# A change to a kernel

A Trainium2 kernel in Tile. Each change is traced through the code before it is run; then its result is given, and at the end why.

## The inputs

From the reference program:

~~~python
D_MODEL = 1024
BATCH = 1
SEQ = 512
DEPTH = 2
GRID_W = 64
CTX_LEN = 256
N_MIXERS = 4
EPS = 1e-6
F32 = jnp.float32
ML_HEADS = 4
ML_DK = 256
ML_DV = 512
ML_QK = ML_HEADS * ML_DK
ML_INNER = ML_HEADS * ML_DV
ML_CHUNK = 64
ML_SPLITS = (ML_QK, 2 * ML_QK, 2 * ML_QK + ML_INNER, 2 * ML_QK + 2 * ML_INNER, 2 * ML_QK + 3 * ML_INNER)
ML_PROJ = 2 * ML_QK + 3 * ML_INNER + 4 * ML_HEADS
AT_HEADS = 16
AT_KV_HEADS = 4
AT_GROUP = AT_HEADS // AT_KV_HEADS
AT_HEAD_DIM = 64
AT_WINDOW = 128
AT_BLOCK = 128
AT_Q = AT_HEADS * AT_HEAD_DIM
AT_KV = AT_KV_HEADS * AT_HEAD_DIM
AT_SPLITS = (AT_Q, AT_Q + AT_KV, AT_Q + 2 * AT_KV)
AT_PROJ = 2 * AT_Q + 2 * AT_KV
ROPE_BASE = 10000.0
SC_WIDTH = D_MODEL
SC_KSIZE = 3
SC_PROJ = 4 * SC_WIDTH
HG_EXPAND = 128
HG_HEADS = D_MODEL // HG_EXPAND
HG_FDIM = HG_HEADS * HG_EXPAND
HG_IDIM = D_MODEL
HG_HEAD_I = HG_IDIM // HG_HEADS
HG_CHUNK = 64
HG_SPLITS = (HG_FDIM, 2 * HG_FDIM, 3 * HG_FDIM, 3 * HG_FDIM + HG_IDIM)
def setup_inputs(seed: int = 0) -> dict:
    key = jax.random.key(seed)
    ks = iter(jax.random.split(key, 40))
    def nrm(shape, scale):
        return scale * jax.random.normal(next(ks), shape, F32)
    n_a, n_b, n_c, n_d = (_layers_of(m) for m in range(N_MIXERS))
    d = D_MODEL
    f_bias = jnp.linspace(3.0, 6.0, ML_HEADS, dtype=F32)
    ml_gate_b = jnp.stack([nrm((n_a, ML_HEADS), 0.1), f_bias + nrm((n_a, ML_HEADS), 0.1),
                           nrm((n_a, ML_HEADS), 0.1), f_bias + nrm((n_a, ML_HEADS), 0.1)], axis=1)
    return {
        'x': nrm((BATCH, SEQ, d), 1.0),
        'c': nrm((BATCH, d), 1.0),
        'ctx': nrm((BATCH, CTX_LEN, d), 1.0),
        'c_ctx': nrm((d,), 1.0),
        'ada_w': nrm((DEPTH, d, 3 * d), 0.5 * d ** -0.5),
        'ada_b': nrm((DEPTH, 3 * d), 0.02),
        'norm_g': 1.0 + nrm((DEPTH, d), 0.02),
        'ml_w_in': nrm((n_a, d, ML_PROJ), d ** -0.5),
        'ml_gate_b': ml_gate_b,
        'ml_head_g': 1.0 + nrm((n_a, ML_INNER), 0.02),
        'ml_w_out': nrm((n_a, ML_INNER, d), ML_INNER ** -0.5),
        'at_w_in': nrm((n_b, d, AT_PROJ), d ** -0.5),
        'at_q_g': 1.0 + nrm((n_b, AT_HEAD_DIM), 0.02),
        'at_k_g': 1.0 + nrm((n_b, AT_HEAD_DIM), 0.02),
        'at_sink': nrm((n_b, AT_HEADS), 1.0),
        'at_w_out': nrm((n_b, AT_Q, d), AT_Q ** -0.5),
        'sc_w_in': nrm((n_c, d, SC_PROJ), d ** -0.5),
        'sc_conv_w': nrm((n_c, SC_KSIZE, SC_WIDTH), SC_KSIZE ** -0.5),
        'sc_conv_b': nrm((n_c, SC_WIDTH), 0.02),
        'sc_w_out': nrm((n_c, SC_WIDTH, d), SC_WIDTH ** -0.5),
        'hg_w_in': nrm((n_d, d, HG_PROJ), d ** -0.5),
        'hg_f_b': nrm((n_d, 2, HG_FDIM), 0.1),
        'hg_lb': nrm((n_d, 2, DEPTH, HG_FDIM), 0.1),
        'hg_head_g': 1.0 + nrm((n_d, HG_IDIM), 0.02),
        'hg_w_out': nrm((n_d, HG_IDIM, d), HG_IDIM ** -0.5),
    }
def setup_inputs(seed=0):
    import zlib
    import numpy as np
    out = dict(_drawn_inputs(seed))
    spreads = {}
    factors = {'ada_b': 3.611,
     'norm_g': 8.0,
     'ml_head_g': 8.0,
     'at_q_g': 8.0,
     'at_k_g': 8.0,
     'at_sink': 8.0}
    for name, (base, spread) in spreads.items():
        noise = np.random.default_rng([zlib.crc32(name.encode()), seed]).standard_normal(out[name].shape)
        drawn = base * np.exp(spread * noise) if base else spread * noise
        out[name] = __import__('jax').numpy.asarray(drawn.astype(out[name].dtype))
    for name, factor in factors.items():
        out[name] = (out[name] * factor).astype(out[name].dtype)
    return out
~~~

## The kernel

This version passes the check below. Parts that the changes do not touch are left out, as marked.

~~~python
from contextlib import ExitStack
import concourse.bass as bass
import concourse.tile as tile
from concourse import mybir
from concourse.masks import make_identity
from concourse._compat import with_exitstack
F32 = mybir.dt.float32
F32R = mybir.dt.float32r
BF16 = mybir.dt.bfloat16
I32 = mybir.dt.int32
AF = mybir.ActivationFunctionType
ALU = mybir.AluOpType
AX = mybir.AxisListType
P = 128
D = 1024
KT = D // P
TL = 512
TC = 256
T = TL + TC
EPS = 1e-6
NH0 = 4
MAGIC = 196608.0
CLAMP = 30.0
NEG = -30000.0
BIG = -(2.0**100)
ACTN = 1
RS0 = 1.34 * 2.0**62
PASSES = ((0, 0), (0, 1), (1, 0))
@with_exitstack
def hybrid_kernel(ctx: ExitStack, tc: tile.TileContext, a: dict, out: bass.AP, dbg=None):
    nc = tc.nc
    ve, se, ge, te, sy = nc.vector, nc.scalar, nc.gpsimd, nc.tensor, nc.sync
    dbg = dbg or {}
    sb = ctx.enter_context(tc.tile_pool(name="sb", bufs=1))
    dr = ctx.enter_context(tc.tile_pool(name="dr", bufs=1, space=bass.MemoryType.DRAM))
    sb0 = tc.alloc_tile_pool(name="sb0", bufs=1, reuse_waits="tile")
    ps0 = tc.alloc_tile_pool(name="ps0", bufs=1, space=bass.MemoryType.PSUM, reuse_waits="tile")
    cnt = [0]
    def mk(pool, shape, dt, tag, bufs=1, name=None):
        cnt[0] += 1
        return pool.tile(shape, dt, tag=tag, bufs=bufs, name=f"{name or tag}{cnt[0]}")
    def t_(shape, dt, tag, bufs=1):
        return mk(sb, shape, dt, tag, bufs)
    def t0(shape, dt, tag, bufs=1):
        return mk(sb0, shape, dt, tag, bufs)
    def big(name):
        return mk(ps0, [P, 1024], F32, "big", 3, name)
    def ch(name):
        return mk(ps0, [P, 1024], F32, "ch", 1, name)
    def tmp(n=T, dt=F32):
        return t0([P, n], dt, "tmp", 5)
    def f32(ap):
        return ap.bitcast(F32)
    def copy(eng, dst, src):
        if eng is se:
            se.copy(dst, src)
        else:
            eng.tensor_copy(dst, src)
    def split(src, hi, lo, he=None, le=None):
        copy(he or se, hi, src)
        return (le or ve).tensor_sub(lo, src, f32(hi))
    def tri(dst, src, d, nb):
        sgn = 1 - 2 * d
        ge.affine_select(out=dst, in_=src, pattern=[[0, nb], [sgn, P]], compare_op=ALU.is_ge,
                         fill=NEG, base=0, channel_multiplier=-sgn)
    vga, vgb = t0([P, 3072], F32, "vga"), t0([P, 3072], F32, "vgb")
# ... lines 67 to 73 left out
    def ada0(i):
        st = stage[i % 11]
        sy.dma_start(st, a["ada"][0, i // 2, :, 1 - i % 2])
        return st
    adab = t_([P, 2, 3, KT], F32, "adab")
    sy.dma_start(adab, a["adab"])
    ng = t_([P, 2, KT], F32, "ng")
    sy.dma_start(ng, a["ng"])
    st0 = [ada0(i) for i in range(2)]
    def load_x():
        xs = [t_([P, 4, T], F32, n) for n in ("xa", "xb")]
        for j in range(KT):
            sy.dma_start(xs[j // 4][:, j % 4], a["xin"][:, j])
        return xs, [xs[j // 4][:, j % 4] for j in range(KT)]
    _, x = load_x()
    hg = t_([P, 16], F32, "hg")
    sy.dma_start(hg, a["hg"])
    gb = t_([P, 1], F32, "gb")
    sy.dma_start(gb, a["gb"])
    ones = t0([P, P], F32, "ones")
    ge.memset(ones, 1.0)
    zero = tmp()[:, 0:P]
    ge.memset(zero, 0.0)
    onesr = t_([P, P], F32R, "onesr")
    ve.tensor_copy(onesr, ones)
    zeror = t0([P, P], F32R, "zeror")
    ve.tensor_copy(zeror, zero)
    sel = []
    for d in range(2):
# ... lines 103 to 105 left out
        sel.append(s)
    ident = t_([P, P], F32, "ident")
    make_identity(nc, ident)
    rowt = t0([P, T], F32, "rowt")
    ge.memset(rowt, 1.0)
    modc = t_([P, 2, 3, KT, 2], F32, "modc")
    bp1 = t_([P, 2, KT], F32, "bp1")
    ve.tensor_scalar(bp1, adab[:, :, 1], 1.0, None, op0=ALU.add)
    def load_w(src, le=None, he=None, raw=None):
        if raw is None:
            raw = t_([P, 1024], F32, "wraw", 2)
        sy.dma_start(raw, src)
        hi = t_([P, 1024], F32R, "whi", 3)
        lo = t_([P, 1024], F32R, "wlo", 3)
        split(raw, hi, lo, he, le)
        return [w.rearrange("p (k c) -> p k c", k=4) for w in (hi, lo)]
    def load_unit(arr, le=None):
        return [load_w(arr[hf], le) for hf in range(2)]
    def after(*insts):
        st = ExitStack()
        for i in insts:
            st.enter_context(tc.issue_after(getattr(i, "ins", i)))
        return st
    def mm3(outs, w, ms, first, last):
        for i, (s, m) in enumerate(PASSES):
            for o, mv in zip(outs, ms):
                te.matmul(o, w[s], mv[m], start=first and i == 0, stop=last and i == 2)
    def rsqrt(dst, v, y, w, prev=None):
        if prev is not None:
            with after(prev):
                tbl = se.preload_act_table_set("natural_log_exp_and_others")
            with after(tbl):
                se.activation(y, v, AF.Ln)
        else:
            se.activation(y, v, AF.Ln)
        exp = se.activation(y, y, AF.Exp, scale=-0.5)
        ve.tensor_mul(w, y, y)
        ve.scalar_tensor_tensor(w, w, -0.5, v, ALU.mult, ALU.mult)
        return exp, ve.scalar_tensor_tensor(dst, w, 1.5, y, ALU.add, ALU.mult)
    def dots(layer, part, j, src, c2, vecs=(0, 1), pool=()):
        for v in vecs:
            if v in pool:
                ge.tensor_mul(src, src, c2[:, v])
                se.activation(src, src, AF.Copy, accum_out=modc[:, layer, part, j, v : v + 1])
                continue
            junk = t0([P, 1024], BF16, "junk", 1)
            ve.tensor_tensor_reduce(
                out=junk, in0=src, in1=c2[:, v], scale=1.0, scalar=0.0,
                op0=ALU.mult, op1=ALU.add, accum_out=modc[:, layer, part, j, v : v + 1])
    def mod_fix(layer, part, j, nv=2):
        m = modc[:, layer, part, j, 0:nv]
        if part == 1:
            ve.tensor_scalar(m, m, bp1[:, layer, j : j + 1], ng[:, layer, j : j + 1], op0=ALU.add, op1=ALU.mult)
        else:
            ve.tensor_scalar(m, m, adab[:, layer, part, j : j + 1], None, op0=ALU.add)
    HL = HC = None
    def hparts(k, lat=True, cx=True):
        r = []
        if lat:
            r.append((HL[:, 0, k], HL[:, 1, k]))
        if cx:
            r.append((HC[:, 0, k], HC[:, 1, k]))
        return r
    for v in range(2):
# ... lines 170 to 174 left out
    for js in parts:
        sq = tmp()
        lastsq = se.activation(sq, x[js[0]], AF.Square)
        if len(js) > 1:
            sq1 = tmp()
            se.activation(sq1, x[js[1]], AF.Square)
            lastadd = ge.tensor_add(sq, sq, sq1)
        for l, r in ((0, TL), (TL, T)):
            laststat = te.matmul(pst[:, l:r], ones, sq[:, l:r], start=(js == (0, 1)), stop=(js == (7,)))
    rstd = t0([P, T], F32, "bc0")
    v_ = tmp()
    ve.tensor_scalar(v_, pst[:, 0:T], 1.0 / D, EPS, op0=ALU.mult, op1=ALU.add)
    rstd_exp, rstd_done = rsqrt(rstd, v_, tmp(), tmp(), lastsq)
    HL = t_([P, 2, KT, TL], F32R, "HL")
    HC = t_([P, 2, KT, TC], F32R, "HC")
    wgt = t0([P, 2048], F32R, "s")
    wg = [wgt[:, i * 1024 : (i + 1) * 1024].rearrange("p (k c) -> p k c", k=KT) for i in range(2)]
    raw = t_([P, 1024], F32, "wraw", 2)
    sy.dma_start(raw, a["wg"])
    with after(lastsq, lastadd):
        split(raw, wgt[:, 0:1024], wgt[:, 1024:2048], se, ge)
    acc = [big("pqk") for _ in range(3)]
    pg = ch("pgate")
    for u in range(2):
        with after(laststat):
            te.matmul(acc[2][:, u * TL : (u + 1) * TL], zeror, wgt[:, 0:TL], start=True, stop=False)
    wq = [[None, None], [None, None]]
    for j in range(KT):
        if j % 4 == 0:
            for u in range(2):
                with after(lastsq if u == j == 0 else rstd_exp, lastadd, *([rstd_done] if j else [])):
                    wq[u][j // 4] = load_w(a["w0"][0, u, j // 4], None if j else ge,
                                           raw=t0([P, 1024], F32, "pb") if u and not j else None)
        for i in (2 * j, 2 * j + 1):
            with after(*([xr0] if j else [])):
# ... lines 210 to 214 left out
        for v, (l, r) in enumerate(((0, TL), (TL, T))):
            se.activation(hf[:, l:r], xr[:, l:r], AF.Identity,
                          scale=modc[:, 0, 1, j, v : v + 1], bias=modc[:, 0, 0, j, v : v + 1])
        split(hf[:, 0:TL], HL[:, 0, j], HL[:, 1, j], se, ge if j else ve)
        split(hf[:, TL:T], HC[:, 0, j], HC[:, 1, j], se, ge)
        st, sp = j == 0, j == KT - 1
        mm3((pg[:, 0:TL], pg[:, TL:T]), (wg[0][:, j], wg[1][:, j]), hparts(j), st, sp)
        for u in range(2):
            w = wq[u][j // 4]
            for f in range(2):
                c = slice(f * P, (f + 1) * P)
                mm3([acc[u][:, f * TL : (f + 1) * TL]], (w[0][:, j % 4, c], w[1][:, j % 4, c]), hparts(j, cx=False), st, sp)
                for i, (wi, m) in enumerate(PASSES):
                    te.matmul(acc[2][:, u * TL + f * TC : u * TL + (f + 1) * TC], w[wi][:, j % 4, c], HC[:, m, j],
                              start=False, stop=sp and f == 1 and i == 2)
    qkp = t0([P, 6144], F32R, "qkp")
    qk = qkp.rearrange("p (m f t) -> p m f t", m=4, f=2)
    for u in range(2):
        for f in range(2):
            split(acc[2][:, u * TL + f * TC : u * TL + (f + 1) * TC], qk[:, 2 * u, f, TL:T], qk[:, 2 * u + 1, f, TL:T])
    for f in range(2):
        for u in range(2):
            evac = split(acc[u][:, f * TL : (f + 1) * TL], qk[:, 2 * u, f, 0:TL], qk[:, 2 * u + 1, f, 0:TL])
    negM_d = dr.tile([64, T], F32, name="negM_d")
    mexp_d = dr.tile([64, T], F32, name="mexp_d")
    gcol = t0([P, 6, 8], F32, "gcol")
    ebcol = t0([P, 6, 8], F32, "ebcol")
    def gates(pg):
# ... lines 243 to 247 left out
        ve.tensor_scalar(t2, f, CLAMP, 0.0, op0=ALU.add, op1=ALU.min)
# ... lines 249 to 252 left out
        ve.tensor_scalar(t2, f, MAGIC, MAGIC, op0=ALU.add, op1=ALU.subtract)
        ve.tensor_sub(f, f, t2)
        def scan(dst, src, op):
            for r, (c0, l0) in ((slice(0, 32), (slice(TL, T), slice(0, TL))),
                                (slice(32, 64), (slice(T - 1, TL - 1, -1), slice(TL - 1, None, -1)))):
                ve.tensor_tensor_scan(dst[r, c0], src[r, c0], src[r, c0], 0.0, op0=op, op1=ALU.bypass)
                last = dst[r, T - 1 : T] if r.start == 0 else dst[r, TL : TL + 1]
                ve.tensor_tensor_scan(dst[r, l0], src[r, l0], src[r, l0], last, op0=op, op1=ALU.bypass)
        scan(t3, t2, ALU.add)
        scan(t2, f, ALU.add)
        fa, fb = t3, t2
        ve.tensor_scalar(f, i_, MAGIC, MAGIC, op0=ALU.add, op1=ALU.subtract)
# ... lines 265 to 274 left out
        sy.dma_start(mexp_d, fa)
        for src, dst in ((f, gcol), (i_, ebcol)):
            pt = ch("pgt")
            for b in range(6):
                te.transpose(pt[:, b * 64 : (b + 1) * 64], src[:, b * P : (b + 1) * P], ident[0:64, 0:64])
            p3 = pt[:, 0:384].rearrange("p (b c) -> p b c", b=6)
            for d in range(2):
                gates.last = ve.tensor_copy(dst[:, :, 4 * d : 4 * d + 4], p3[:, :, 32 * d : 32 * d + 4])
    def proj_ft(unit, f, name):
        pb = big(name)
        for k in range(KT):
            hi, lo = unit[k // 4]
            c = slice(f * P, (f + 1) * P)
            mm3((pb[:, 0:TL], pb[:, TL:T]), (hi[:, k % 4, c], lo[:, k % 4, c]), hparts(k), k == 0, k == KT - 1)
        return pb
    def q_k(h):
        qkp = t0([P, 6144], F32R, "qkp")
        v = qkp.rearrange("p (m f t) -> p m f t", m=4, f=2)
        for u in range(2):
            unit = load_unit(a["w0"][h, u])
            for f in range(2):
                pb = proj_ft(unit, f, "pqk")
                split(pb[:, 0:T], v[:, 2 * u, f], v[:, 2 * u + 1, f])
        return qkp, v
    def scores(v):
        s = t0([P, 3584], F32, "s")
        for b in (4, 5, 0, 1, 2, 3):
            pb = big("psc")
            ks = slice(b * P, (b + 1) * P)
            for f in range(2):
                w = (v[:, 2, f, ks], v[:, 3, f, ks])
                lat, cx = [[(v[:, 0, f, l:r], v[:, 1, f, l:r])] for l, r in ((0, TL), (TL, T))]
                if b < 4:
                    mm3((pb[:, 0:TL],), w, lat, f == 0, f == 1)
                else:
                    mm3((pb[:, 0:TL], pb[:, TL:T]), w, lat + cx, f == 0, f == 1)
            o, n = (b * TL, TL) if b < 4 else (2048 + (b - 4) * T, T)
            scores.last = se.mul(s[:, o : o + n], pb[:, 0:n], 0.0625)
        return s
    def decay(h, s, qkp):
# ... lines 315 to 318 left out
        def col(t, b, d):
            return t[:, b, 4 * d + h : 4 * d + h + 1]
        def rows(d):
            nM[d] = t0([P, T], F32, f"bc{d}")
            sy.dma_start(nM[d], negM_d[32 * d + h : 32 * d + h + 1].partition_broadcast(P))
            sy.dma_start(rowt[32 * d : 32 * d + 1], mexp_d[32 * d + h : 32 * d + h + 1])
            nD[d] = tmp()
            tri(nD[d].rearrange("p (b t) -> p b t", t=P), nM[d].rearrange("p (b t) -> p b t", t=P), d, 6)
        def ebl(d, b, *ranges):
            e = tmp()
            l, r = b * P, (b + 1) * P
            se.activation(e[:, l:r], nD[d][:, l:r], AF.Exp, bias=col(gcol, b, d))
            for lo, hi in ranges:
                se.activation(e[:, lo:hi], nM[d][:, lo:hi], AF.Exp, bias=col(gcol, b, d))
            return e
        def mul(dst, e, d, b, s_ap):
            ve.scalar_tensor_tensor(dst, e, col(ebcol, b, d), s_ap, ALU.mult, ALU.mult)
        n = 0
        def den_split(acc):
            hl = [tmp(T, F32R), tmp(T, F32R)]
            split(acc, hl[0], hl[1])
            return hl
        def den_mm(d, hl):
            nonlocal n
            for i in range(2):
                for lo, hi in ((0, TL), (TL, T)):
                    te.matmul(pd[:, lo:hi], sel[d], hl[i][:, lo:hi], start=(n == 0), stop=(n == 3))
                n += 1
# ... lines 347 to 366 left out
        hl = den_split(acc)
        yield
        pd = ch("pden")
        den_mm(1, hl)
# ... lines 371 to 386 left out
        hl = den_split(acc)
        yield
        den_mm(0, hl)
        den = tmp()[0:64]
# ... lines 391 to 419 left out
        for b in (4, 5, 0, 1, 2, 3):
# ... lines 421 to 423 left out
            pl[b] = (hi, lo)
        yield pl
    def v_proj(h, vv):
        for u in range(2):
            unit = load_unit(a["w0"][h, 2 + u], ge)
            for tp in range(3):
                pb = big("pv")
                pbv = pb.rearrange("p (b c) -> p b c", b=2)
                for b in range(2):
                    n = 2 * tp + b
                    for k in range(KT):
                        hk = [(HL[:, m, k, n * P : (n + 1) * P] if n < 4 else HC[:, m, k, (n - 4) * P : (n - 3) * P])
                              for m in range(2)]
                        w = unit[k // 4]
                        mm3((pbv[:, b, 0:256],), hk, [(w[0][:, k % 4], w[1][:, k % 4])], k == 0, k == KT - 1)
                split(pbv[:, :, 0:256], *[m[:, 2 * tp : 2 * tp + 2, u * 256 : (u + 1) * 256] for m in vv])
                yield
    def pv(vv, pl, s):
        H = s[:, 0 : 4 * T].rearrange("p (e t) -> p e t", e=4)
        ss = tmp()
        for e in range(4):
            pb = big("ppv")
            ec = slice(e * P, (e + 1) * P)
            for n, b in enumerate((4, 5, 0, 1, 2, 3)):
                hi, lo = pl[b]
# ... lines 449 to 453 left out
            if e == 0:
                se.activation(ss, pb[:, 0:T], AF.Square)
            else:
                sq = tmp()
                lastsq = se.activation(sq, pb[:, 0:T], AF.Square)
                ge.tensor_add(ss, ss, sq)
        hl = [tmp(T, F32R), tmp(T, F32R)]
        split(ss, hl[0], hl[1])
        pb = ch("pss")
        for i in range(2):
# ... lines 464 to 466 left out
        ve.tensor_scalar(v, pb[:, 0:T], 1.0 / 512, EPS, op0=ALU.mult, op1=ALU.add)
        r = t0([P, T], F32, "bc0")
        rsqrt(r, v, tmp(), tmp(), lastsq)
        for e in range(4):
            (ge if e % 2 else ve).tensor_mul(H[:, e], H[:, e], r)
        return H
    def o_z(h, finish, pre=None):
# ... lines 474 to 476 left out
        else:
            xb = t_([P, 4, T], F32, "xb")
            so_t = [xb[:, 0], xb[:, 1]]
        for half in range(2):
            uo = load_unit(a["w0"][h, 4 + 2 * half])
            so = []
            for f in range(2):
                pb = proj_ft(uo, f, "po")
                t = so_t[f]
                se.activation(t, pb[:, 0:T], AF.Tanh, scale=0.5)
                so.append(t)
                if pre:
                    pre(2 * half + f, t)
            yield
            uz = load_unit(a["w0"][h, 5 + 2 * half])
            for f in range(2):
# ... lines 493 to 495 left out
                for l, r in [(TL, T), (0, TL)] if h == 3 and e == 3 else [(0, T)]:
                    se.activation(t[:, l:r], pb[:, l:r], AF.Tanh, scale=0.5)
                    ve.scalar_tensor_tensor(t[:, l:r], t[:, l:r], 1.0, pb[:, l:r], ALU.add, ALU.mult)
                    finish(e, t, so[f], l, r)
            yield
    def w_out(h, g, parts, done=None, ws=None):
        for u in range(4):
            hi, lo = ws[u] if ws else load_w(a["wo0"][h, u], ge)
            for f in range(2):
                dt = 2 * u + f
                pb = big("pwo")
                c = slice(f * P, (f + 1) * P)
                for e in range(4):
                    mm3([pb[:, l:r] for _, l, r in parts], (hi[:, e, c], lo[:, e, c]),
                        [(g[0][:, e, l:r], g[1][:, e, l:r]) for _, l, r in parts], e == 0, e == 3)
                for v, l, r in parts:
                    ve.scalar_tensor_tensor(x[dt][:, l:r], pb[:, l:r], modc[:, 0, 2, dt, v : v + 1], x[dt][:, l:r],
                                            ALU.mult, ALU.add)
                if done:
                    done(dt)
            yield
    LAT, CTX = (0, 0, TL), (1, TL, T)
    def run(gen):
        for _ in gen:
            pass
    gates(pg)
    s = scores(qk)
    ve.tensor_scalar(hg, hg, 0.25, None, op0=ALU.mult)
    todo = [(0, 2, j, 2) for j in range(KT)] + [(1, p, j, 2 if p < 2 else 1) for p in range(3) for j in range(KT)]
    stage = [vga[:, 2048:3072], t0([P, 1024], F32, "qkt")]
    def mods(n):
        for _ in range(min(n, len(todo))):
            layer, part, j, nv = todo.pop(0)
            st = stage[len(todo) % 2]
            sy.dma_start(st, a["ada"][layer, j, :, part])
            dots(layer, part, j, st, c2, range(nv), pool=(1,) if len(todo) > 18 else ())
            mod_fix(layer, part, j, nv)
    xa = t_([P, 4, T], F32, "xa")
    def keep(e, t, so, l, r):
        ve.scalar_tensor_tensor(xa[:, e], so, 1.0, t, ALU.add, ALU.mult)
    dec = decay(0, s, qkp)
    oz = o_z(0, keep)
    next(dec)
    next(oz)
    with after(gates.last, scores.last):
        mods(4)
    next(oz)
    next(dec)
    mods(6)
    next(oz)
    next(oz)
    pl = next(dec)
    stage[1] = t0([P, 1024], F32, "pb")
    mods(4)
    vgb = t0([P, 3072], F32R, "vgb")
    vv = [t_([P, 6, 512], F32R, "xb"), vgb.rearrange("p (t e) -> p t e", t=6)]
    for _ in v_proj(0, vv):
        mods(3)
    mods(len(todo))
    H = pv(vv, pl, s)
    g = [m.rearrange("p (e t) -> p e t", e=4) for m in (t0([P, 3072], F32R, "vga"), vgb)]
    for e in range(4):
        t = tmp()
        ve.scalar_tensor_tensor(t, xa[:, e], hg[:, e : e + 1], H[:, e], ALU.mult, ALU.mult)
        split(t, g[0][:, e], g[1][:, e])
    xs, x = load_x()
    for h in range(1, NH0):
        qkp, qk = q_k(h)
        wo = w_out(h - 1, g, (LAT, CTX))
        next(wo)
        s = scores(qk)
        dec = decay(h, s, qkp)
        next(dec)
        next(wo)
        next(wo)
        next(dec)
        next(wo)
        vgs = [t0([P, 3072], F32R, n) for n in ("vga", "vgb")]
        vv = [m.rearrange("p (t e) -> p t e", t=6) for m in vgs]
        vp = v_proj(h, vv)
        next(vp)
        pl = next(dec)
        run(vp)
        H = pv(vv, pl, s)
        g = [m.rearrange("p (e t) -> p e t", e=4) for m in vgs]
        def pre(e, so, H=H):
            ve.scalar_tensor_tensor(so, so, 1.0, H[:, e], ALU.add, ALU.mult)
        def gated(e, t, so, l, r, g=g, h=h):
            t = t[:, l:r]
            ve.scalar_tensor_tensor(t, t, hg[:, 4 * h + e : 4 * h + e + 1], so[:, l:r], ALU.mult, ALU.mult)
            split(t, g[0][:, e, l:r], g[1][:, e, l:r])
        run(o_z(h, gated, pre))
    def sums(part, ss):
        _, l, r = part
        def done(dt):
            if dt == 0:
                se.activation(ss, x[0][:, l:r], AF.Square)
            else:
                sq = tmp()[:, 0 : r - l]
                done.last = se.activation(sq, x[dt][:, l:r], AF.Square)
                ve.tensor_add(ss, ss, sq)
        return done
    def norm1(part, ss, h1, prev):
        v, l, r = part
        n = r - l
        pb = ch("pstat")[:, 0:n]
        te.matmul(pb, ones, ss, start=True, stop=True)
        w = tmp()[:, 0:n]
        ve.tensor_scalar(w, pb, 1.0 / D, EPS, op0=ALU.mult, op1=ALU.add)
        rsqrt(ss, w, tmp()[:, 0:n], tmp()[:, 0:n], prev)
        for j in range(KT):
            xr, hf = tmp()[:, 0:n], tmp()[:, 0:n]
            (ge if j % 3 else ve).tensor_mul(xr, x[j][:, l:r], ss)
            ve.tensor_scalar(hf, xr, modc[:, 1, 1, j, v : v + 1], modc[:, 1, 0, j, v : v + 1], op0=ALU.mult, op1=ALU.add)
            split(hf, h1[:, 0, j], h1[:, 1, j])
    ssc, ssl = t0([P, TC], F32, "bc0"), t0([P, TL], F32, "bc1")
    w3a, w3s = t0([P, 6, 4, 256], F32R, "qkp"), t0([P, 3584], F32R, "s")
    w3b = w3s[:, 0:2048].rearrange("p (m k c) -> p m k c", m=2, k=4)
    ws = []
    for u in range(4):
        hi, lo = (w3a[:, 2 * u], w3a[:, 2 * u + 1]) if u < 3 else (w3b[:, 0], w3b[:, 1])
        raw = t_([P, 1024], F32, "wraw", 2)
        sy.dma_start(raw, a["wo0"][3, u])
        split(raw.rearrange("p (k c) -> p k c", k=4), hi, lo)
        ws.append((hi, lo))
    kunit = load_unit(a["w1"][0])
    vunit = [load_w(a["w1"][1, 0])]
    pbt = t0([P, 1792], F32R, "pb")
    raw = t_([P, 1024], F32, "wraw", 2)
    sy.dma_start(raw, a["w1"][1, 1])
    vh = [pbt[:, 0:1024], w3s[:, 2048:3072]]
    split(raw, *vh)
    vunit.append([m.rearrange("p (k c) -> p k c", k=4) for m in vh])
    sums_c, sums_l = sums(CTX, ssc), sums(LAT, ssl)
    run(w_out(3, g, (CTX,), sums_c, ws))
    HC = t_([P, 2, KT, TC], F32R, "HC")
    norm1(CTX, ssc, HC, sums_c.last)
    run(w_out(3, g, (LAT,), sums_l, ws))
    HL = t_([P, 2, KT, TL], F32R, "HL")
    norm1(LAT, ssl, HL, sums_l.last)
    ps0.release()
    sb0.release()
    sb1 = tc.alloc_tile_pool(name="sb1", bufs=1, reuse_waits="tile")
    ps1 = tc.alloc_tile_pool(name="ps1", bufs=1, space=bass.MemoryType.PSUM, reuse_waits="tile")
    def t1(shape, dt, tag, bufs=1):
        return mk(sb1, shape, dt, tag, bufs)
    def tmp1():
        return t1([P, TL], F32, "tmp1", 4)
    def bank(name, tag="b1", bufs=2):
        return mk(ps1, [P, 512], F32, tag, bufs, name)
    sy.dma_start(xs[0][:, :, TL:T], a["cs"])
    cos, sin = xs[0][:, 0:2, TL:T], xs[0][:, 2:4, TL:T]
    def two(ap):
        return ap.rearrange("p (a b) -> p a b", a=2)
    gn = t1([P, 4], F32, "gn")
    sy.dma_start(gn, a["gn"])
    ve.tensor_scalar(gn[:, 0:2], gn[:, 0:2], 0.125, None, op0=ALU.mult)
    snk = t1([P, 16], F32, "snk")
    sy.dma_start(snk, a["snk"].partition_broadcast(P))
    nsnk = t1([P, 16], F32, "nsnk")
    ve.tensor_scalar(nsnk, snk, -1.0, None, op0=ALU.mult)
    bd = t1([P, P], F32, "bd")
    sy.dma_start(bd, a["bd"])
    mraw = t1([P, 3, P], F32, "tmp1", 4)
    ge.memset(mraw, 0.0)
    for i in range(2):
        sgn = 1 - 2 * i
        ge.affine_select(out=mraw[:, 2 * i], in_=mraw[:, 2 * i], pattern=[[sgn, P]], compare_op=ALU.is_ge, fill=BIG,
                         base=0, channel_multiplier=-sgn)
    mask = t1([P, 3, P], F32R, "mask")
    ve.tensor_copy(mask, mraw)
    identr = t1([P, P], F32R, "identr")
    ve.tensor_copy(identr, ident)
    def proj1(unit, cx, dsts):
        for k in range(KT):
            w = unit[k // 4]
            for f, dst in enumerate(dsts):
                c = slice(f * P, (f + 1) * P)
                mm3((dst,), (w[0][:, k % 4, c], w[1][:, k % 4, c]), hparts(k, lat=not cx, cx=cx), k == 0, k == KT - 1)
    def heads4(unit, cx, g0, en):
        n = TC if cx else TL
        pa, pb = bank("Lq")[:, 0:n], bank("Lq")[:, 0:n]
        proj1(unit, cx, (pa, pb))
        qa, qb = t1([P, TL], F32, "qa")[:, 0:n], t1([P, TL], F32, "qb")[:, 0:n]
        s0, s1 = tmp1()[:, 0:n], tmp1()[:, 0:n]
        se.activation(s0, pa, AF.Square)
        se.mul(qa, pa, gn[:, g0 : g0 + 1])
        lastsq = se.activation(s1, pb, AF.Square)
        se.mul(qb, pb, gn[:, g0 + 1 : g0 + 2])
        en.tensor_add(s0, s0, s1)
        return qa, qb, s0, lastsq
    def rope(qa, qb, en):
        t, u = tmp1(), tmp1()
        en.tensor_mul(two(u), two(qb), sin)
        en.tensor_mul(two(t), two(qa), sin)
        en.tensor_mul(two(qa), two(qa), cos)
        en.tensor_mul(two(qb), two(qb), cos)
        ve.tensor_sub(qa, qa, u)
        ve.tensor_add(qb, qb, t)
    def regroup(qa, qb, n):
        hl = dr.tile([2, 64, 4, n], F32, name=f"hl{cnt[0]}")
        hi = t1([P, 2, TL], F32R, "qhi")[:, :, 0:n]
        for o, q in enumerate((qa, qb)):
            lo = q.bitcast(F32R)
            split(q, hi[:, o], lo)
            for m, src in enumerate((hi[:, o], lo)):
                sy.dma_start(hl[m, 32 * o : 32 * o + 32].rearrange("q i t -> (q i) t"), f32(src))
        return hl
    K1 = t1([P, 2, T], F32R, "K1")
    K2 = t1([P, 4, T], F32R, "K2")
    V = t1([P, 6, 4, P], F32R, "V")
    def keys(unit, part):
        v, l, r = part
        n = r - l
        qa, qb, s0, lastsq = heads4(unit, v == 1, 2, ve)
        yield
        pn = bank("Lss")[:, 0:n]
        te.matmul(pn, bd, s0, start=True, stop=True)
        v_, y, w = tmp1()[:, 0:n], tmp1()[:, 0:n], tmp1()[:, 0:n]
        ve.tensor_scalar(v_, pn, 1.0 / 64, EPS, op0=ALU.mult, op1=ALU.add)
        rsqrt(w, v_, y, w, lastsq)
        ve.tensor_mul(qa, qa, w)
        ve.tensor_mul(qb, qb, w)
        if v == 0:
            rope(qa, qb, ve)
        hl = regroup(qa, qb, n)
        for odd in range(2):
            b = 64 * odd
            for dst, m, p in ((K2[:, odd::2, l:r], 1, b), (K2[:, odd::2, l:r], 0, 64 - b), (K1[:, :, l:r], 0, b)):
                ge.dma_start(dst[p : p + 64], hl[m, :, odd::2])
        yield
    def values(unit, blocks):
        for b in blocks:
            pv_ = bank("Lv", "T", 2)[:, 0:256]
            for k in range(KT):
                hk = [(HL[:, m, k, b * P : (b + 1) * P] if b < 4 else HC[:, m, k, (b - 4) * P : (b - 3) * P])
                      for m in range(2)]
                w = unit[k // 4]
                mm3((pv_,), hk, [(w[0][:, k % 4], w[1][:, k % 4])], k == 0, k == KT - 1)
            p3 = pv_.rearrange("p (g e) -> p g e", g=4)
            split(p3, V[:, b, :, 0:64], V[:, b, :, 64:128])
    def queries(g):
        unit = load_unit(a["w1"][2 + 2 * g], ge if g else ve)
        qa, qb, s0, _ = heads4(unit, False, 0, ve)
        yield
        pn = bank("Lss")[:, 0:16]
        for n in range(4):
            te.matmul(pn[:, 4 * n : 4 * n + 4], s0[:, n * P : (n + 1) * P], bd[:, 0:4], start=True, stop=True)
        nrm = t1([P, 3, 16], F32, "nrm", 2)
        v, y, w = nrm[:, 0], nrm[:, 1], nrm[:, 2]
        ve.tensor_scalar(v, pn, 1.0 / 64, EPS, op0=ALU.mult, op1=ALU.add)
        ve.tensor_scalar(y.bitcast(I32), v.bitcast(I32), 1, 0x3FFFFFFF, op0=ALU.logical_shift_right, op1=ALU.bitwise_xor)
        ve.tensor_scalar(y, y, RS0, None, op0=ALU.mult)
        for _ in range(3):
            ve.tensor_mul(w, y, y)
            ve.scalar_tensor_tensor(w, w, -0.5, v, ALU.mult, ALU.mult)
            ve.scalar_tensor_tensor(y, w, 1.5, y, ALU.add, ALU.mult)
        rope(qa, qb, ve)
        hl = regroup(qa, qb, TL)
        Q = t1([P, 4, TL], F32R, "Q", 2)
        for m in range(2):
            p = 64 * (m ^ g % 2)
            ge.dma_start(Q[p : p + 64], hl[m])
        yield Q, y
    kc = keys(kunit, CTX)
    next(kc)
    values(vunit, (4, 5))
    vh = t1([P, 2, 4, 256], F32R, "Q", 2)
    raw = t_([P, 1024], F32, "wraw", 2)
    sy.dma_start(raw, a["w1"][1, 1])
    split(raw.rearrange("p (k c) -> p k c", k=4), vh[:, 0], vh[:, 1])
    vunit[1] = (vh[:, 0], vh[:, 1])
    kl = keys(kunit, LAT)
    next(kc)
    next(kl)
    next(kl)
    q0 = queries(0)
    next(q0)
    values(vunit, (0, 1, 2, 3))
    Qs, szs, Gs, wos = {0: next(q0)}, {}, {}, {}
    prow = t_([P, 6, 640], F32, "HC")
    prow2 = t1([P, 2, 640], F32, "prow2")
    prn = [0]
    szt = t1([P, 4, TC], F32, "szt")
    def prob():
        i = prn[0] % 8
        prn[0] += 1
        return prow[:, i] if i < 6 else prow2[:, i - 6]
    def gate_z(g):
        unit = load_unit(a["w1"][3 + 2 * g], ge if g else ve)
        sz = xs[1][:, :, TL:T] if g % 2 else szt
        for half in range(2):
            pz = bank("Lz")
            ts = slice(256 * half, 256 * half + 256)
            for f in range(2):
                for k in range(KT):
                    w = unit[k // 4]
                    c = slice(f * P, (f + 1) * P)
                    mm3((two(pz)[:, f],), (w[0][:, k % 4, c], w[1][:, k % 4, c]), [(HL[:, 0, k, ts], HL[:, 1, k, ts])],
                        k == 0, k == KT - 1)
            t = sz[:, half : 4 : 2]
            se.activation(t, two(pz), AF.Tanh, scale=0.5)
            ve.scalar_tensor_tensor(t, t, 1.0, two(pz), ALU.add, ALU.mult)
            yield sz
    def span(n):
        return max(n - 1, 0), min(n + 1, 3)
    def front(g, n, Q, rq):
        base = slice(0, 64) if g % 2 == 0 else slice(64, 128)
        lo_b, hi_b = span(n)
        k0, k1 = lo_b * P, (hi_b + 1) * P
        w = k1 - k0
        ts = slice(n * P, (n + 1) * P)
        nmx = t1([P, 2, 4], F32, "negm", 3)
        sums = t1([P, 4], F32, "sums", 3)
        pr = [prob()[:, 0 : w + TC] for _ in range(4)]
        for p2 in range(2):
            sc = mk(ps1, [P, 1536], F32, "sc", 1, "Lsc")
            for e in range(2):
                i = 2 * p2 + e
                lc = sc[:, 1024 : 1024 + w] if e else sc[:, 512 - w : 512]
                te.matmul(lc, Q[:, i, ts], K2[:, g, k0:k1], start=True, stop=False)
                te.matmul(lc, Q[base, i, ts], K1[base, g // 2, k0:k1], start=False, stop=False)
                if 0 < n < 3:
                    te.matmul(lc.rearrange("p (b t) -> p b t", b=3)[:, 0:3:2], identr, mask[:, 0:3:2], start=False, stop=True)
                else:
                    te.matmul(lc, identr, mask[:, 1:3] if n == 0 else mask[:, 0:2], start=False, stop=True)
                dst = sc[:, 512 + e * TC : 512 + (e + 1) * TC]
                te.matmul(dst, Q[:, i, ts], K2[:, g, TL:T], start=True, stop=False)
                te.matmul(dst, Q[base, i, ts], K1[base, g // 2, TL:T], start=False, stop=True)
            h2 = slice(2 * p2, 2 * p2 + 2)
            both = sc[:, 512 - w : 1024 + w].rearrange("p (e c) -> p e c", e=2)
            nm2 = nmx[:, 1, h2]
            ve.tensor_reduce(nmx[:, 0, h2], both, axis=AX.X, op=ALU.max, negate=True)
            ve.tensor_mul(nm2, nmx[:, 0, h2], rq[:, 4 * n + 2 * p2 : 4 * n + 2 * p2 + 2])
            ve.tensor_tensor(nm2, nm2, nsnk[:, 4 * g + 2 * p2 : 4 * g + 2 * p2 + 2], op=ALU.min)
            for e in range(2):
                i = 2 * p2 + e
                se.activation(pr[i], both[:, e], AF.Exp, bias=nmx[:, 1, i : i + 1], scale=rq[:, 4 * n + i : 4 * n + i + 1],
                              accum_out=sums[:, i : i + 1])
        es = t1([P, 4], F32, "es", 2)
        ve.tensor_add(es, snk[:, 4 * g : 4 * g + 4], nmx[:, 1])
        se.activation(es, es, AF.Exp)
        ve.tensor_add(es, es, sums)
        ve.reciprocal(es, es)
        for i in range(4):
# ... lines 841 to 846 left out
    def back(g, n, pr, sz, G):
        lo_b, hi_b = span(n)
        nl = hi_b - lo_b + 1
        ts = slice(n * P, (n + 1) * P)
        po = bank("Lpv", "po", 1)
        blocks = [(lo_b + j, j, 2 + j) for j in range(nl)] + [(4 + j, nl + j, j) for j in range(2)]
        for bi, (kb, *at) in enumerate(blocks):
            pt = bank("LT", "T", 2)
            for i in range(4):
                c = at[i % 2] * P
# ... lines 857 to 859 left out
            for m in range(2):
                te.matmul(po, V[:, kb, g], hl[:, m], start=(bi == 0 and m == 0), stop=(bi == len(blocks) - 1 and m == 1))
        ot = t1([P, 2, P], F32, "ot")
        o2 = t1([P, 2, P], F32, "o2")
        pov = po.rearrange("p (a b t) -> p a b t", a=2, b=2)
        for e in range(2):
            pp = slice(64 * e, 64 * e + 64)
            se.copy(ot[pp], pov[0:64, :, e])
            ve.tensor_add(o2[pp], ot[pp], pov[64:128, :, e])
        last = (g, n) in LASTS
        en = ve if last else ge
        en.tensor_mul(o2, o2, sz[:, n // 2 : 4 : 2, P * (n % 2) : P * (n % 2) + P])
        split(o2, G[:, 0, :, ts], G[:, 1, :, ts], se if last else ge, en)
    ve.tensor_scalar(modc[:, 1, 2, :, 0:1], modc[:, 1, 2, :, 0:1], 0.5, None, op0=ALU.mult)
    def w_out1(g, G):
        for u in range(2):
            w = [m.rearrange("p a b -> p (a b)").rearrange("p (e c) -> p e c", e=2) for m in load_w(a["wo1"][g, u], ge)]
            for f in range(4):
                dt = 4 * u + f
                pb = bank("Lwo")
                c = slice(f * P, (f + 1) * P)
                for e in range(2):
                    mm3((pb,), (w[0][:, e, c], w[1][:, e, c]), [(G[:, 0, e], G[:, 1, e])], e == 0, e == 1)
                ve.scalar_tensor_tensor(x[dt][:, 0:TL], pb, modc[:, 1, 2, dt, 0:1], x[dt][:, 0:TL], ALU.mult, ALU.add)
            yield
    def w_out_last(G):
        ws = [[m.rearrange("p a b -> p (a b)").rearrange("p (e c) -> p e c", e=2) for m in load_w(a["wo1"][3, u], ge)]
              for u in range(2)]
        for half in range(2):
            ts = slice(256 * half, 256 * half + 256)
            for u, w in enumerate(ws):
                for fp in range(2):
                    pb = bank("Lwo")
                    for b in range(2):
                        c = slice((2 * fp + b) * P, (2 * fp + b + 1) * P)
                        for e in range(2):
                            mm3((two(pb)[:, b],), (w[0][:, e, c], w[1][:, e, c]), [(G[:, 0, e, ts], G[:, 1, e, ts])],
                                e == 0, e == 1)
                    for b in range(2):
                        dt = 4 * u + 2 * fp + b
                        ve.scalar_tensor_tensor(x[dt][:, ts], two(pb)[:, b], modc[:, 1, 2, dt, 0:1], x[dt][:, ts],
                                                ALU.mult, ALU.add)
                        sy.dma_start(out[dt][:, ts], x[dt][:, ts])
                yield
    LASTS = ((3, 1), (3, 3))
    steps = [(g, n) for g in range(4) for n in range(4)]
    z0 = gate_z(0)
    next(z0)
    szs[0] = next(z0)
    pr = front(0, 0, *Qs[0])
    qg = zg = None
    for i, (g, n) in enumerate(steps):
        if n == 0:
            Gs[g] = t1([P, 2, 2, TL], F32R, "G", 2)
            if g < 3:
                qg, zg = queries(g + 1), gate_z(g + 1)
        if i + 1 < len(steps):
            g1 = steps[i + 1][0]
            nxt = front(*steps[i + 1], *Qs[g1])
        back(g, n, pr, szs[g], Gs[g])
        pr = nxt
        if g < 3:
            if n == 0:
                next(qg)
            elif n == 1:
                next(zg)
                Qs[g + 1] = next(qg)
            elif n == 2:
                szs[g + 1] = next(zg)
        if 0 < g < 3 and n >= 2 or g == 3 and n < 2:
            next(wos[g - 1])
        if n == 3 and g < 3:
            wos[g] = w_out1(g, Gs[g])
        if g == 3 and n == 1:
            wos[3] = w_out_last(Gs[3])
        if g == 3 and n >= 2:
            next(wos[3])
        if g == 3 and n == 3:
            run(wos[3])
    ps1.release()
    sb1.release()
def layout(inp):
    import numpy as np
    d = {}
    C = np.ascontiguousarray
# ... lines 945 to 950 left out
    d["hg"] = C(inp["ml_head_g"][0].reshape(16, P).T)
    def unit(w):
        return w.reshape(2, 4, P, 256).transpose(0, 2, 1, 3).reshape(2, P, 1024)
    w = inp["ml_w_in"][0]
    u0 = []
    for h in range(NH0):
        q, k = w[:, 256 * h : 256 * h + 256], w[:, 1024 + 256 * h : 1280 + 256 * h]
        vv, o, z = (w[:, 2048 * (i + 1) + 512 * h : 2048 * (i + 1) + 512 * h + 512] for i in range(3))
        u0.append([unit(m) for m in (q, k, vv[:, :256], vv[:, 256:], o[:, :256], z[:, :256], o[:, 256:], z[:, 256:])])
    d["w0"] = C(np.array(u0))
    wg = np.zeros((KT, P, P), np.float32)
# ... lines 962 to 971 left out
    def pick(c0, g):
        cols = [c0 + 64 * (4 * g + i) + idx[o] for o in range(2) for i in range(4)]
        cols = np.array(cols).reshape(2, 4, 32).transpose(0, 2, 1)
        return unit(w[:, cols.reshape(-1)])
    u1 = [pick(1024, 0), unit(w[:, 1280:1536])]
    for g in range(4):
        u1 += [pick(0, g), unit(w[:, 1536 + 256 * g : 1792 + 256 * g])]
    d["w1"] = C(np.array(u1))
    d["wo1"] = C(inp["at_w_out"][0].reshape(4, 2, P, 2, 512).transpose(0, 3, 2, 1, 4).reshape(4, 2, P, 1024))
    qg, kg = inp["at_q_g"][0].reshape(2, 32), inp["at_k_g"][0].reshape(2, 32)
    d["gn"] = C(np.stack([np.repeat(v, 4) for v in (qg[0], qg[1], kg[0], kg[1])], 1))
    d["bd"] = np.tile(np.eye(4, dtype=np.float32), (32, 32))
# ... lines 984 to 989 left out
def kernel(**inputs):
    import numpy as _np
    import concourse.bacc as _bacc
    from concourse.bass_utils import run_bass_kernel_spmd as _run
    arrays = layout({k: _np.asarray(v) for k, v in inputs.items()})
    nc = _bacc.Bacc("TRN2", target_bir_lowering=False, num_devices=1)
    aps = {k: nc.dram_tensor(k, v.shape, mybir.dt.from_np(v.dtype), kind="ExternalInput").ap() for k, v in arrays.items()}
    o = nc.dram_tensor("out_0_dram", (KT, P, TL), F32, kind="ExternalOutput").ap()
# ... lines 998 to 1003 left out
~~~

## The check

Each version is built for the chip and then run in the instruction-level simulator with its race detector on. The run must end, and the outputs must be finite and agree with the reference within bounds. A version can fail by a data race, a semaphore race, a deadlock, NaN or inf, wrong values, a read of memory that it has not written, or a refusal by the build. The simulator fills memory that was never written with NaN and refuses most reads of bytes that still belong to an earlier tile. Tile gives a tile its slot at its first write; tiles of one tag take their slots in the order in which the code first writes them, while other ready work may be reordered; a deadlock over slots is found when the kernel is built.

## Change 1, to the kernel above

~~~diff
--- before.py
+++ after.py
@@ -608,7 +608,7 @@
             (ge if j % 3 else ve).tensor_mul(xr, x[j][:, l:r], ss)
             ve.tensor_scalar(hf, xr, modc[:, 1, 1, j, v : v + 1], modc[:, 1, 0, j, v : v + 1], op0=ALU.mult, op1=ALU.add)
             split(hf, h1[:, 0, j], h1[:, 1, j])
-    ssc, ssl = t0([P, TC], F32, "bc0"), t0([P, TL], F32, "bc1")
+    ssc, ssl = t0([P, TC], F32, "bc0"), t0([P, 2, TC], F32, "bc1")
     w3a, w3s = t0([P, 6, 4, 256], F32R, "qkp"), t0([P, 3584], F32R, "s")
     w3b = w3s[:, 0:2048].rearrange("p (m k c) -> p m k c", m=2, k=4)
     ws = []
@@ -626,13 +626,11 @@
     vh = [pbt[:, 0:1024], w3s[:, 2048:3072]]
     split(raw, *vh)
     vunit.append([m.rearrange("p (k c) -> p k c", k=4) for m in vh])
-    sums_c, sums_l = sums(CTX, ssc), sums(LAT, ssl)
-    run(w_out(3, g, (CTX,), sums_c, ws))
-    HC = t_([P, 2, KT, TC], F32R, "HC")
-    norm1(CTX, ssc, HC, sums_c.last)
-    run(w_out(3, g, (LAT,), sums_l, ws))
-    HL = t_([P, 2, KT, TL], F32R, "HL")
-    norm1(LAT, ssl, HL, sums_l.last)
+    HC, HL = t_([P, 2, KT, TC], F32R, "HC"), t_([P, 2, KT, TL], F32R, "HL")
+    for part, ss, h1 in ((CTX, ssc, HC), ((0, 0, TC), ssl[:, 0], HL[:, :, :, 0:TC]), ((0, TC, TL), ssl[:, 1], HL[:, :, :, TC:TL])):
+        sums_p = sums(part, ss)
+        run(w_out(3, g, (part,), sums_p, ws))
+        norm1(part, ss, h1, sums_p.last)
     ps0.release()
     sb0.release()
     sb1 = tc.alloc_tile_pool(name="sb1", bufs=1, reuse_waits="tile")
@@ -666,16 +664,20 @@
     ve.tensor_copy(mask, mraw)
     identr = t1([P, P], F32R, "identr")
     ve.tensor_copy(identr, ident)
-    def proj1(unit, cx, dsts):
+    def proj1(unit, h, dsts):
         for k in range(KT):
             w = unit[k // 4]
             for f, dst in enumerate(dsts):
                 c = slice(f * P, (f + 1) * P)
-                mm3((dst,), (w[0][:, k % 4, c], w[1][:, k % 4, c]), hparts(k, lat=not cx, cx=cx), k == 0, k == KT - 1)
-    def heads4(unit, cx, g0, en):
+                mm3((dst,), (w[0][:, k % 4, c], w[1][:, k % 4, c]), [(h[:, 0, k], h[:, 1, k])], k == 0, k == KT - 1)
+    def heads4(unit, cx, g0, en, steps=1):
         n = TC if cx else TL
         pa, pb = bank("Lq")[:, 0:n], bank("Lq")[:, 0:n]
-        proj1(unit, cx, (pa, pb))
+        for i in range(steps):
+            if i:
+                yield
+            ts = slice(n // steps * i, n // steps * (i + 1))
+            proj1(unit, (HC if cx else HL)[:, :, :, ts], (pa[:, ts], pb[:, ts]))
         qa, qb = t1([P, TL], F32, "qa")[:, 0:n], t1([P, TL], F32, "qb")[:, 0:n]
         s0, s1 = tmp1()[:, 0:n], tmp1()[:, 0:n]
         se.activation(s0, pa, AF.Square)
@@ -707,7 +709,7 @@
     def keys(unit, part):
         v, l, r = part
         n = r - l
-        qa, qb, s0, lastsq = heads4(unit, v == 1, 2, ve)
+        qa, qb, s0, lastsq = yield from heads4(unit, v == 1, 2, ve, 2 - v)
         yield
         pn = bank("Lss")[:, 0:n]
         te.matmul(pn, bd, s0, start=True, stop=True)
@@ -736,7 +738,7 @@
             split(p3, V[:, b, :, 0:64], V[:, b, :, 64:128])
     def queries(g):
         unit = load_unit(a["w1"][2 + 2 * g], ge if g else ve)
-        qa, qb, s0, _ = heads4(unit, False, 0, ve)
+        qa, qb, s0, _ = yield from heads4(unit, False, 0, ve)
         yield
         pn = bank("Lss")[:, 0:16]
         for n in range(4):
@@ -766,12 +768,14 @@
     split(raw.rearrange("p (k c) -> p k c", k=4), vh[:, 0], vh[:, 1])
     vunit[1] = (vh[:, 0], vh[:, 1])
     kl = keys(kunit, LAT)
+    next(kl)
     next(kc)
+    values(vunit, (0, 1))
     next(kl)
     next(kl)
     q0 = queries(0)
     next(q0)
-    values(vunit, (0, 1, 2, 3))
+    values(vunit, (2, 3))
     Qs, szs, Gs, wos = {0: next(q0)}, {}, {}, {}
     prow = t_([P, 6, 640], F32, "HC")
     prow2 = t1([P, 2, 640], F32, "prow2")
~~~

### Trace

1. The diff, hunk by hunk.
   - `ssl` changes from `[P, TL]` to `[P, 2, TC]`: tag `bc1`, one slot, 2048 bytes per partition either way.
   - The tail of layer 0 now runs w_out(3) and norm1 three times (context, latent 0:256, latent 256:512). The `HC` and `HL` tiles are made before the loop. Tags touched: `big`, `ch`, `tmp`, `bc0`, `bc1`, `HC`, `HL`.
   - `proj1` takes an activation slice `h` instead of calling `hparts`.
   - `heads4` becomes a generator with `steps`. It fills its two `b1` banks in column slices and yields between slices.
   - `keys` and `queries` use `yield from`; latent keys use `2 - v` = 2 steps.
   - The driver order becomes next(kl), next(kc), values (0, 1), next(kl), next(kl), with values (2, 3) after next(q0).

2. `ssl[:, 0]` and `ssl[:, 1]` are 256 fp32 columns each. In `sums`, dt == 0 does `se.activation(ss, x[0][:, l:r], AF.Square)` with r - l = 256, and later trips use `tmp()[:, 0 : r - l]`, so shapes match. The second half is written by its own dt == 0 trip before `te.matmul(pb, ones, ss, start=True, stop=True)` reads it. No byte of either half is read unwritten.

3. Does making `HC` and `HL` early displace the old tiles? A slot is given at the first write, which is `split(hf, h1[:, 0, j], h1[:, 1, j])` in norm1. The old tiles are read by q_k, v_proj and o_z of h = 3, all traced earlier; `w_out(3, ...)` reads `g` and `ws` only. In the first trip `HC` gets j = 0..7; in the second `HL[:, :, :, 0:TC]`; in the third `HL[:, :, :, TC:TL]`. All 512 latent columns are covered, closed by the slices 0:256 and 256:512.

4. w_out in three passes: for part `(0, TC, TL)`, mm3 writes `pb[:, 256:512]` of a fresh `big` tile, e = 0..3, start on e == 0 and stop on e == 3. The update reads `pb[:, l:r]`, the same columns, and scales by `modc[:, 0, 2, dt, 0]`. The context pass writes columns 512:768, as before. Each x column is updated once. The weights in `ws` live in `qkp` and `s`, and nothing reuses those tags before the release.

5. proj1 slices. For latent keys n = 512 and steps = 2, so ts = 0:256, then 256:512. `(HC if cx else HL)[:, :, :, ts]` gives `h[:, 0, k]` of shape [128, 256] against `pa[:, ts]` of 256 columns. For context n = 256, steps = 1, ts = 0:256. For queries ts = 0:512. The shapes agree.

6. Does the second slice's start harm the first? A starting matmul clears the written bits of the whole 2 KiB bank but not its data, as the Trainium skill's PSUM page states. The group on 0:256 has finished its k = 7 stop before the k = 0 start on 256:512, and nothing accumulates on 0:256 again. The values survive.

7. Generator counts. kc: the first next runs heads4 with steps = 1 (no inner yield) and stops at the keys yield; the second runs the rest. kl: the first next stops inside heads4 after slice 0; the second does slice 1, the squares and the `qa`/`qb` writes, then yields; the third does the rest. q0 needs two nexts and gets two. `return qa, qb, s0, lastsq` passes through `yield from`. Python runs through.

8. Slots of tag `b1`, from `bank(name, tag="b1", bufs=2)`. "Lq" and "Lss" are names only, so both use this tag with two slots. First writes in new code order:
   - kc's pa and pb: slots 0 and 1.
   - kl's pa and pb, in `next(kl)` before the second `next(kc)`: they follow when kc's banks are released.
   - kc's `pn = bank("Lss")[:, 0:n]`, first written by `te.matmul(pn, bd, s0, start=True, stop=True)`.
   
   In the old order kc's pn came before kl's pa and pb. Now it comes after, and kl's pair fills both slots.

9. Can kl's pair take its slots? kc's pa and pb are read by the squares and `se.mul(qa, pa, ...)`, `se.mul(qb, pb, ...)` in the first next(kc). Those need only gn and the first `qa`/`qb` slots, so the banks come free and kl's pair enters.

10. Can kl's pair be released before pn? The readers of kl's pa are `se.activation(s0, pa, AF.Square)` and `se.mul(qa, pa, gn[:, g0 : g0 + 1])`; pb is read likewise into s1 and qb. The slice 1 matmuls may be pulled ahead of the blocked pn, as they need only `HL` and `kunit`. The writes to kl's qa and qb remain: `t1([P, TL], F32, "qa")` and `"qb"` have bufs = 1, so each needs kc's tile of that tag to be finished.

11. When is kc's qa finished? After `next(kc)` its accessors include `ve.tensor_mul(qa, qa, w)` and the split and DMAs of `regroup`. Here w comes from `rsqrt(w, v_, y, w, lastsq)`, v_ from `ve.tensor_scalar(v_, pn, ...)`, and so from pn. kc's qb is the same through `ve.tensor_mul(qb, qb, w)`.

12. The ring closes: kc's pn waits for a `b1` slot; both are held by kl's pa and pb; their release waits for `se.mul` into kl's qa and qb; those wait for the single `qa` and `qb` slots held by kc; those wait for w, hence for pn. Could reordering help? pn cannot take a slot ahead of kl's pa and pb, because tiles of one tag are first written in code order, and kl's qa cannot precede kc's. Both banks are in the ring, so there is no spare slot.

13. Other tags, briefly. `values` uses tag `T` with two banks and its own readers into `V`, so splitting it into (0, 1) and (2, 3) adds no hold. `values(vunit, (2, 3))` reads `vunit[1]`, whose `Q` slot is held until then; `next(q0)` before it stops ahead of the `Q` tile, so that tag is in order. No new operand is put on GpSimd from PSUM. SBUF does not grow.

14. Weighing: the layer 0 tail, the slicing and the bit handling hold up on the printed lines. The slot cycle of steps 8 to 12 occurs on every schedule, and no left-out line lies inside it. The forecast is that the build finds a deadlock over slots before the simulator computes anything.

Verdict before the run: it deadlocks (chance of passing: 3 in 100).

### Result

The version deadlocked.

~~~text
DeadlockException: Deadlock detected!
Tile Lss846_7705 (needed by I-7706, InstMatmult from kernel.py::715) is waiting for a slot of tag 'b1' of pool 'ps1' (bufs=2); all of that tag's slots are held by Lq844_7655, Lq845_7656.
Tile whi891_8060 (needed by I-8062, InstTensorCopy from kernel.py::56) is waiting for a slot of tag 'whi' of pool 'sb' (bufs=3); all of that tag's slots are held by whi865_7886, whi868_7892, whi888_8054.
Tile wraw920_8309 (needed by I-8310, InstDMACopy from kernel.py::117) is waiting for a slot of tag 'wraw' of pool 'sb' (bufs=2); all of that tag's slots are held by wraw890_8058, wraw917_8303.
If the tiles on a line above must be live at the same time, raise bufs= for their tag or give some of them another tag.
  line 1002, in kernel: with tile.TileContext(nc) as tc:
~~~

## Trying a fix

Steps 8 to 12 found this ring. Lss846 is the context `pn`, waiting for a `b1` slot of `ps1`; Lq844 and Lq845 are the latent pair opened by the added first `next(kl)`. The `whi` and `wraw` lines are later weight loads behind it. A repair must give the keys' `pn` a bank outside `b1`.

~~~diff
--- before.py
+++ after.py
@@ -712,5 +712,5 @@
         qa, qb, s0, lastsq = yield from heads4(unit, v == 1, 2, ve, 2 - v)
         yield
-        pn = bank("Lss")[:, 0:n]
+        pn = bank("Lss", "po", 1)[:, 0:n]
         te.matmul(pn, bd, s0, start=True, stop=True)
         v_, y, w = tmp1()[:, 0:n], tmp1()[:, 0:n], tmp1()[:, 0:n]
~~~

Tag `po` has one bank, first used by `back` much later, so the context `pn` enters at once, `w` follows, and kc frees `qa` and `qb` for kl. The latent `pn` then takes `po` after the context one is read. PSUM stays at 2 + 2 + 3 + 1 = 8 banks, and the new driver order stays. The remaining risk is a fault in the sliced tail or in the later weight slots that the deadlock hid; the recounted orders show none. Chance of passing: 87 in 100.

The patched version passed the check.

The run confirms that the ring is gone, and that the sliced tail and the new driver order pass together; no hunk was tested alone, and the patched version was not run on a chip. The patch cures the fault and keeps the early latent start. In exchange, the two keys `pn` tiles and the first `po` tile of `back` now take turns in one bank. The sentence that a repair must give `pn` a bank outside `b1` is too strong: with the first `next(kl)` put after the second `next(kc)`, `pn` would again come before kl's pair in `b1`, at the price of that part of the new order. `queries` keeps its `pn` in `b1`, where the code shows no such ring.

## Why change 1 failed

The deciding rule, first writes in code order within a tag, is stated with the check: the context `pn` cannot pass kl's pair in `b1`, although its matmul is otherwise ready. The earlier kernel had `next(kc)` twice before any `next(kl)`, so `pn` took its slot before kl's pair existed.

On a chip. The build stops while the instructions are being ordered, so no program exists and nothing reaches a chip.

The trace in hindsight. Steps 8 to 12 decided it and hold: the two-slot tag, the new first-write order, and the single `qa` and `qb` slots. The message confirms the tag, the waiting tile and the holders; the `qa` and `qb` part is read from the code. Step 10 leaves out that kl's squares are held too: they write kl's `s0` and `s1`, of tag `tmp1`, whose first writes come in the code after kc's `v_`, `y` and `w`, which need `pn`. Step 9 says that the readers of kc's pair need only `gn` and the first `qa` and `qb` slots; the squares also need `tmp1` slots for kc's `s0` and `s1`, which do not wait for `pn`, so the ring is the same. Step 3 says that `w_out(3, ...)` reads `g` and `ws` only; it also reads `modc` and `x`, but neither `HC` nor `HL`, so its conclusion is unaffected. The patched version bears out steps 2 to 7 and 13 as far as the check goes: the split `ssl`, the early `HC` and `HL`, the second start in one bank and the split `values` calls all stand in it and pass. The trace did not foresee the `whi` and `wraw` lines.

To carry over. When a generator's step is moved ahead of another's, list the first writes of each shared tag in the new order and ask whether the tiles now holding all slots can be released without the tile that waits; follow single-slot tags such as `qa` and `qb` too.
